# A change to a kernel

A Trainium2 kernel in raw Bass. Each change is traced through the code before it is run; then its result is given, and at the end why.

## The inputs

From the reference program:

~~~python
D_MODEL = 1024
BATCH = 1
SEQ = 256
DEPTH = 2
N_A_LAYERS = DEPTH // 2
N_B_LAYERS = DEPTH - N_A_LAYERS
D_FF = 4 * D_MODEL
NORM_EPS = 1e-6
CHUNK = 128
SGU_WIDTH = D_MODEL
SGU_GROUPS = 8
SGU_GROUP_DIM = SGU_WIDTH // SGU_GROUPS
N_HEADS = 16
N_KV_HEADS = 4
HEADS_PER_GROUP = N_HEADS // N_KV_HEADS
HEAD_DIM = D_MODEL // N_HEADS
CMP_BLOCK = 32
CMP_STRIDE = 16
CMP_HIDDEN = 4 * HEAD_DIM
SEL_BLOCK = 64
N_SELECT = 16
WINDOW = 512
Q_BLOCK = 16
N_BRANCH = 3
FORCE_SCORE = 1e4
DEPTH_2 = 1
GRID_W = 64
CTX_LEN = 256
D_MIX = D_MODEL
GLA_WIDTH = D_MIX // 2
GLA_HEADS = 4
GLA_DV = GLA_WIDTH // GLA_HEADS
GLA_DK = GLA_DV // 2
GLA_QK = GLA_HEADS * GLA_DK
GLA_LOWRANK = 16
GLA_TAU = 16.0
GLA_CHUNK = 64
SC_WIDTH = D_MIX - GLA_WIDTH
D_FF_2 = 2816
EPS = 1e-6
COL_K = 0
COL_V = COL_K + GLA_QK
COL_AF = COL_V + GLA_WIDTH
COL_AB = COL_AF + GLA_LOWRANK
COL_Q = COL_AB + GLA_LOWRANK
COL_OG = COL_Q + GLA_QK
COL_SB = COL_OG + GLA_WIDTH
COL_SC = COL_SB + SC_WIDTH
def setup_inputs(seed=0):
    out = dict(first_inputs(seed))
    for name, value in second_inputs(seed + 1).items():
        if name != "x":
            out[name + "_2"] = value
    return out
def setup_inputs(seed=0):
    import zlib
    import numpy as np
    out = dict(_drawn_inputs(seed))
    spreads = {}
    factors = {'a_ln_b': 3.484,
     'cmp_b1': 5.343,
     'cmp_b2': 3.077,
     'ctx_2': 3.372,
     'b_ada_2': 4.681,
     'g_post_mix_2': 3.356,
     'g_post_ffn_2': 3.361,
     'b_af_2': 5.338,
     'b_ab_2': 5.387,
     'g_head_2': 8.0,
     'b_sc_2': 32.502,
     'b_cf_2': 8.0}
    for name, (base, spread) in spreads.items():
        noise = np.random.default_rng([zlib.crc32(name.encode()), seed]).standard_normal(out[name].shape)
        drawn = base * np.exp(spread * noise) if base else spread * noise
        out[name] = jnp.asarray(drawn.astype(out[name].dtype))
    for name, factor in factors.items():
        out[name] = (out[name] * factor).astype(out[name].dtype)
    return out
~~~

## The kernel

This version passes the check below. Parts that the changes do not touch are left out, as marked.

~~~python
import concourse.bass as bass
from concourse import mybir
F32 = mybir.dt.float32
F32R = mybir.dt.float32r
BF16 = mybir.dt.bfloat16
I8 = mybir.dt.int8
ALU = mybir.AluOpType
ACT = mybir.ActivationFunctionType
AX = mybir.AxisListType
P = 128
T = 256
D = 1024
# ... lines 13 to 19 left out
MIDS = (6, 4, 5)
# ... lines 21 to 24 left out
class Plan:
    def __init__(self):
        self.src, self.kind, self.order = [], [], []
        self.nm, self.na, self.ab, self.um = [], [], [], []
        self.width = []
        self.parts = []
        self.bank = []
        self.turn = 0
    def restart(self):
        self.turn = 0
# ... lines 35 to 49 stand in the diff
        self.kind.append("A")
        self.order.append(len(self.na) - 1)
        self.parts.append(len(src) if isinstance(src, list) else 1)
        self.src.append(src)
    def last_use(self, bank, before=None):
        n = len(self.bank) if before is None else before
        return max([v + 1 for v in range(n) if self.bank[v] == bank], default=0)
def cols(w, c0, n=256):
    return w.rearrange("(k p) n -> p k n", p=P)[:, :, c0:c0 + n]
def rows(w, r0, n=2):
    return w.rearrange("(k p) n -> p k n", p=P)[:, r0:r0 + n, :]
def build(nc, I, out, upto="ffn2"):
# ... lines 62 to 64 left out
    pl = Plan()
# ... lines 66 to 101 left out
    def ada_loads(n):
        for _ in range(n):
            ada_load()
    ada_loads(4)
    if has("gmlp"):
        M_V, M_U, M_AO = [], [], []
        for j in range(12):
            ada_loads([0, 0, 4, 1, 1, 1, 1, 0, 4, 1, 0, 0][j])
            if j < 4:
                wv = I["a_w_in"][0].rearrange("(k p) n -> p k n", p=P)
                M_V.append(pl.m(wv[:, 4 * (j // 2):4 * (j // 2) + 4, 1024 + 512 * (j % 2):1536 + 512 * (j % 2)], 2 * (j // 2)))
                if j >= 2:
                    pl.bank[-2:] = V_BANKS[j - 2]
                pl.turn = 2
            elif j < 8:
                M_U.append(pl.m(cols(I["a_w_in"][0], 256 * (j - 4))))
            else:
                M_AO.append(pl.m(rows(I["a_w_out"][0], 2 * (j - 8)), 0))
# ... lines 120 to 125 left out
    def ffn_loads(f):
        pl.restart()
        win, wout = I["ff_w_in"][f], I["ff_w_out"][f]
        M_FF[f] = pl.m(cols(win, 0))
        pl.m(cols(win, 256))
        for c in range(16):
            pl.m(rows(wout, 2 * c), 0)
            ada_loads(FF_ADA[f][c])
            if c < 14:
                pl.m(cols(win, 256 * (c + 2)))
    if has("ffn0"):
        ffn_loads(0)
    if has("attn"):
        pl.restart()
        kv_cols = lambda j: cols(I["kv_w"], 256 * j)
# ... lines 141 to 144 left out
        q_cols = [(cols(I["b_w_in"][0], 256 * c), 1, CH) for c in range(4)]
        for n, (src, mids, width) in enumerate([(kv_cols(j), 1, CH) for j in (4, 3, 5)] + q_cols[0:1] +
                                               [(rows(I["cmp_w1"][j], 8 * c, 8), 0, CH) for j in range(2) for c in range(2)] +
                                               q_cols[1:2] + [(cols(I["b_w_in"][0], 1024, 48), 1, 384)] + q_cols[2:4]):
            ada_loads(1 if n < 4 or n >= 8 else 0)
            if n == 10:
                pl.turn += 2
            late.append(pl.m(src, mids, width))
# ... lines 153 to 158 left out
    if has("gla"):
        pl.restart()
# ... lines 161 to 168 stand in the diff
        M_SB = [pl.m(cols(w2, 1568 + 256 * j)) for j in range(2)]
        M_OG = [pl.m(cols(w2, 1056 + 256 * j)) for j in range(2)]
        WO_ORDER = (2, 3, 0, 1)
        M_WO = [pl.m(rows(I["w_out_2"][0], 2 * j), 0) for j in WO_ORDER]
        ada_loads(4)
        O_BANKS, MS_BANKS = [5, 6], [7, pl.bank[pl.um[M_OG[1]]]]
    if has("ffn2"):
# ... lines 176 to 179 left out
        M_UP[0], M_GA[0] = pl.m(cols(wup, 0), 0), pl.m(cols(wup, FF2), 0)
        for c in range(CF):
            if c + 1 < CF:
                M_UP[c + 1] = pl.m(cols(wup, 256 * (c + 1)), 0)
                M_GA[c + 1] = pl.m(cols(wup, FF2 + 256 * (c + 1)), 0)
# ... lines 185 to 202 left out
    hh, hl = hcat[:, :, 0, :], hcat[:, :, 1, :]
    oK = take(16384)
    gcat = sb("gcat", [P, KT, 2, T], F32R, oK)
    gh, gl = gcat[:, :, 0, :], gcat[:, :, 1, :]
# ... lines 207 to 310 left out
    WIN = NG * NC
# ... lines 312 to 314 left out
    qk = r("qk", [P, 4, T])
    kctx = r("kctx", [P, 2, T])
    vx = r("vx", [P, 2, 512])
    vctx = r("vctx", [P, 2, 512])
# ... lines 319 to 342 left out
    ct = rS("ct", [P, 4, T])
    sct = rS("sct", [P, 4, T])
    eb = rS("eb", [P, 2, 4, T])
    ebs = [eb[:, 0, :, :], eb[:, 1, :, :], eb_c[:, :, :], vctx[:, :, :].rearrange("p a (b t) -> p (a b) t", t=T)]
# ... lines 347 to 357 left out
    banks = nc.alloc_psum_tensor("bank", [P, 8 * 512], F32)
    ps = [banks[:, 512 * i:512 * i + 512] for i in range(8)]
    sems = {}
    def sem(name):
        if name not in sems:
            sems[name] = nc.alloc_semaphore(name)
        return sems[name]
    raw_full = [sem(f"raw_full{i}") for i in range(RAW)]
    s_hi, s_lo, s_mm = sem("hi_ready"), sem("lo_ready"), sem("chunk_multiplied")
    s_ada, s_mac, s_sum = sem("ada_multiplied"), sem("ada_added"), sem("ada_partitions_summed")
    s_row, s_col, s_read, s_mod = sem("ada_rows_copied"), sem("ada_columns_ready"), sem("ada_columns_read"), sem("mod_ready")
    s_mid = sem("mid_evacuated")
# ... lines 370 to 408 left out
                                       sem("pairs_evacuated"), sem("pairs_split"))
    s_pcm, s_one = sem("cmp_weights_zeroed"), sem("ones_beside_values")
# ... lines 411 to 416 stand in the diff
    s_B, s_qe, s_qi = sem("decays_cumulated"), sem("state_decays"), sem("q_for_states")
    s_D, s_Ex, s_E, s_lev, s_A = (sem("level_differences"), sem("level_decays"), sem("level_operands"),
                                  sem("level_multiplied"), sem("attention_filled"))
    s_ctm, s_cva = sem("conv_input_gated"), sem("conv_middle_tap")
# ... lines 421 to 459 left out
    with block:
# ... lines 461 to 464 left out
        def _(sp):
# ... lines 466 to 503 left out
        def _(act):
# ... lines 505 to 536 left out
            def hi(m):
                full(act, pl.nm[m])
                if m >= SPL:
                    act.wait_ge(s_mm, m - SPL + 1)
                w = pl.width[m]
                act.activation(whi[:, m % SPL, 0:w], raw[:, pl.nm[m] % RAW, 0:w], ACT.Copy).then_inc(s_hi, 1)
            def splits(upto_m):
                while split_next[0] < min(upto_m, NM):
                    hi(split_next[0])
                    split_next[0] += 1
            def ada_row(b):
# ... lines 548 to 550 left out
                act.activation(stage[:, :], ps[ADA_BANK][:, :], ACT.Copy).then_inc(s_row, 1)
            def gain_row(u, half):
# ... lines 553 to 555 left out
                act.activation(gain[:, 512 * half:512 * half + 512], ps[GAIN_BANKS[u][half]][:, :], ACT.Copy).then_inc(s_gain, 1)
            n_v = [0]
            def root_of(sums, tt):
                n_v[0] += 1
                act.wait_ge(s_v, n_v[0])
                act.activation(root[:, tt:tt + 1], sums[:, tt, 1:2], ACT.Sqrt, scale=0.25 / D, bias=sv[:, 0, tt:tt + 1])\
# ... lines 562 to 564 left out
            def y_squares(u, m, tt):
                for i in (2 * tt, 2 * tt + 1):
                    if i < 3:
                        act.wait_ge(s_yb, 3 * u + i + 1)
                    else:
                        act.wait_ge(s_mm, m + 1)
# ... lines 571 to 596 left out
            def modulate(o, c, shift, transposed, banks=X_BANKS, kts=range(KT)):
                act.wait_ge(s_mod, mods_done(S0X if shift == S0 and kts[0] == 0 else S2 if shift == CTX else shift))
                for kt in kts:
# ... lines 600 to 603 left out
                    act.activation(t32[:, kt, :], ps[banks[kt // 2]][:, T * (kt % 2):T * (kt % 2) + T], ACT.Identity,
                                   scale=coef[:, c, kt:kt + 1], bias=mod[:, shift, kt:kt + 1])\
# ... lines 606 to 617 left out
            if has("gmlp"):
                for j in range(2):
                    m = M_V[2 + j]
                    act.wait_ge(s_mm, m + 1)
                    for tt in range(2):
                        act.activation(v_tm[:, tt, 512 * j:512 * j + 512], ps[V_BANKS[j][tt]][:, :], ACT.Gelu_apprx_tanh).then_inc(s_mid, 1)
                    splits(m + 4)
                for j in range(4):
# ... lines 626 to 628 left out
                    act.wait_ge(s_mm, m + 1)
                    act.activation(u_fm[:, 2 * j:2 * j + 2, :], ps[pl.bank[pl.um[m]]][:, :].rearrange("p (k t) -> p k t", t=T),
                                   ACT.Gelu_apprx_tanh).then_inc(s_mid, 1)
# ... lines 632 to 645 left out
            def ffn(f, u):
                m0, c0 = M_FF[f], 16 * f
                u0 = pl.um[m0]
                def epi(c):
                    m = m0 + (2 * c - 1 if c else 0)
                    act.wait_ge(s_mm, m + 1)
# ... lines 652 to 654 left out
                    act.activation(fr[:, :], ps[pl.bank[u0 + c]][:, :], ACT.Relu).then_inc(s_mid, 1)
                    act.wait_ge(s_mid, u0 + c + 1)
# ... lines 657 to 697 left out
            if has("attn"):
# ... lines 699 to 702 left out
                def mid_of(m):
                    return ps[pl.bank[pl.um[m]]]
                def evac(m, dst, view):
                    act.wait_ge(s_mm, m + 1)
                    act.activation(dst, view(mid_of(m)), ACT.Copy).then_inc(s_mid, 1)
                two = lambda b: b[:, :].rearrange("p (k t) -> p k t", k=2)
                act.wait_ge(s_h, 32)
                for j, (m, fm_) in enumerate(((M_KC, kc_fm), (M_VC, vc_fm))):
                    evac(m, fm_[:, :, :], two)
                    splits(m + 4)
                    act.wait_ge(s_mid, pl.um[m] + 1)
# ... lines 714 to 717 left out
                for m, fm_, to in ((M_KS, ks_fm, kc[:, :, NCP:NCP + T]), (M_KW, kw_fm, kw[:, :, :])):
                    evac(m, fm_[:, :, :], two)
                    splits(m + 4)
                    act.wait_ge(s_mid, pl.um[m] + 1)
# ... lines 722 to 730 left out
                evac(M_Q[0], qT[:, 0:2, :], two)
                splits(M_CW[1][1] + 1)
                for j in range(2):
                    act.wait_ge(s_mm, M_CW[j][1] + 1)
                    act.activation(ht[:, j, :], ps[j][0:WIN, 0:T], ACT.Copy).then_inc(s_ht, 1)
                    splits((M_GT, M_Q[2])[j] + 1)
                evac(M_Q[1], qT[:, 2:4, :], two)
# ... lines 738 to 744 left out
                evac(M_Q[2], qT[:, 4:6, :], two)
                act.wait_ge(s_gtT, 1)
                act.activation(gate[:, :, :], ps[4][:, 0:96].rearrange("p (t n) -> p t n", t=2), ACT.Exp, scale=-1.0).then_inc(s_gexp, 1)
                splits(M_BO[1] + 1)
                def exps(h):
                    p, hp = h // 2, h % 2
                    if hp == 0:
                        act.wait_ge(s_cx, p + 1)
                        c_ = pcm[:, p % 2, :, :, 0:NCP]
                        act.activation(c_, c_, ACT.Exp, scale=HD ** -0.5)
                    act.wait_ge(s_nb, h + 1)
                    for qt in range(2):
                        for br in range(2):
                            c = 2 * qt + br
                            p_ = pp[p % 2][:, hp, part(qt, br)]
                            ins = act.activation(p_, p_, ACT.Exp, bias=nb[:, p % 2, hp, c:c + 1], scale=HD ** -0.5)
                    ins.then_inc(s_exp, 1)
                def copy_head(h):
# ... lines 763 to 766 left out
                    act.activation(pts[:, hp, 0:512], ps[4][:, :], ACT.Copy).then_inc(s_Tev, 1)
# ... lines 768 to 770 left out
                    act.activation(pts[:, hp, 512:512 + n], ps[5][:, 0:n], ACT.Copy).then_inc(s_Tev, 1)
                def high(p):
# ... lines 773 to 775 left out
                    act.activation(hh[:, p, :].rearrange("p (t n) -> p t n", t=2), turned(p), ACT.Copy).then_inc(s_oev, 1)
                exps(0)
                exps(1)
                evac(M_Q[3], qT[:, 6:8, :], two)
# ... lines 780 to 804 left out
            if has("gla"):
                modulate(6, A_N8, S2, (s_xT, 16))
                splits(M_K2 + 3)
                two = lambda b: b[:, :].rearrange("p (k t) -> p k t", k=2)
                def evac2(m, which, dst, func=ACT.Copy, scale=1.0, view=two):
                    if which == 0:
                        act.wait_ge(s_mm, m + 1)
                    act.activation(dst, view(ps[pl.bank[pl.um[m] + which]]), func, scale=scale).then_inc(s_mid, 1)
# ... lines 813 to 827 stand in the diff
                for b in range(4):
                    ins = act.activation(lt[b], ps[b][:, :], ACT.Abs)
                link(ins)
                for b in range(4):
                    ins = act.activation(lt[b], lt[b], ACT.Exp, scale=-1.0)
                link(ins)
# ... lines 834 to 841 stand in the diff
                    act.activation(wc[:, tt, :], ps[tt][:, :], ACT.Exp, scale=1.0 / 16).then_inc(s_wc, 1)
                act.wait_ge(s_B, 1)
                act.activation(qi[:, 0:2, :], bx[:, 0:2, :], ACT.Exp, scale=1.0 / 16)
                for j in range(2):
                    ins = act.activation(qi[:, 2 + j, :], bx[:, 2 + j, :], ACT.Exp, bias=tot[:, j:j + 1], scale=-1.0 / 16)
                ins.then_inc(s_qe, 1)
                def decays(l):
                    act.wait_ge(s_D, l + 1)
                    act.activation(ebs[l % 4], ebs[l % 4], ACT.Exp, scale=1.0 / 16).then_inc(s_Ex, 1)
                def first_fill(n):
                    act.wait_ge(s_lev, n + 1)
                    for par in range(2):
                        src = ps[2 * (n % 2) + par][:, :].rearrange("p (c i) -> p c i", i=P)
                        dst = (a_x if n == 1 else a_d)[:, par, :, :, :].rearrange("p t g i -> p (t g) i")
# ... lines 856 to 872 stand in the diff
                                         bias=vec[:, C_BSC + k:C_BSC + k + 1])
                ins.then_inc(s_cva, 1)
# ... lines 875 to 882 stand in the diff
                act.activation(cvh, sct[:, :, :], ACT.Copy).then_inc(s_cvh, 1)
                evac2(M_OG[1], 0, og[:, 2:4, :], func=ACT.Silu)
                splits(M_WO[0] + 3)
                act.wait_ge(s_o4, 1)
                for b in range(2):
                    ins = act.activation(o2[:, 2 * b:2 * b + 2, :], two(ps[O_BANKS[b]]), ACT.Square)
                ins.then_inc(s_o2, 1)
                act.wait_ge(s_ms4, 1)
                for b in range(2):
                    act.activation(n4[:, 2 * b:2 * b + 2, :], two(ps[MS_BANKS[b]]), ACT.Ln, bias=eps[:, 0:1], scale=D / P)\
                       .then_inc(s_l4, 1)
                act.wait_ge(s_l4, 2)
                act.activation(r4[:, :, :], n4[:, :, :], ACT.Exp, scale=-0.5).then_inc(s_r4, 1)
                use_roots()
                splits(M_WO[3] + 2)
                gain_row(U_GLA, 0)
                gain_row(U_GLA, 1)
                end_of_stage(U_GLA, M_WO[3])
            if has("ffn2"):
# ... lines 902 to 904 left out
                def conv_epi(c):
                    act.wait_ge(s_mm, M_UP[c] + 1)
# ... lines 907 to 910 left out
                    act.activation(ut[:, :, :], bank[:, :].rearrange("p (k t) -> p k t", t=T), ACT.Copy)
                    for k in range(2):
                        b_, w_ = C_BCF + 2 * c + k, C_WCF + 22 * 4 + 2 * c + k
                        ins = act.activation(cvt[:, k, :], bank[:, T * k:T * k + T], ACT.Identity,
                                             bias=vec[:, b_:b_ + 1], scale=vec[:, w_:w_ + 1])
# ... lines 916 to 923 left out
                    act.activation(chi[:, c % 2, :], fa[:, :, :].rearrange("p k t -> p (k t)"), ACT.Copy).then_inc(s_chi, 1)
# ... lines 925 to 932 left out
        def _(dve):
# ... lines 934 to 975 left out
            def splits(upto_m):
                while split_next[0] < min(upto_m, NM):
                    n = next_load[0]
                    if pl.kind[n] == "M":
                        lo(pl.order[n])
                        split_next[0] += 1
                    elif not on_pe(pl.ab[pl.order[n]]):
                        mac(pl.order[n])
                    next_load[0] += 1
# ... lines 985 to 1124 left out
            if has("gmlp"):
                splits(M_U[2] + 1)
                dve.wait_ge(s_mid, pl.um[M_V[3]] + 2)
# ... lines 1128 to 1149 left out
                dve.wait_ge(s_mid, pl.um[M_U[3]] + 1)
                dve.wait_ge(s_mm, M_U[3] + 1)
                for b in range(4):
# ... lines 1153 to 1159 left out
                    dve.tensor_tensor(hl[:, q, :], h32[:, q, :], hh[:, q, :], ALU.subtract).then_inc(s_oa, 1)
# ... lines 1161 to 1166 left out
            def ffn(f, u, gain_of):
                m0, c0 = M_FF[f], 16 * f
                mid0 = pl.um[m0]
                def epi(c):
                    dve.wait_ge(s_mid, mid0 + c + 1)
                    if c >= 3:
                        dve.wait_ge(s_mm, m0 + 2 * (c - 3) + 3)
# ... lines 1174 to 1177 left out
                for c in range(16):
# ... lines 1179 to 1198 left out
                    if c in CTX_STEPS and f == 1 and has("gla"):
                        b = CTX_STEPS.index(c)
                        split_h(5, gh, gl, range(2 * b, 2 * b + 2))
# ... lines 1202 to 1205 left out
            if has("ffn0"):
                update_x(U_GMLP, 1, late=S0B)
                split_h(1, hh, hl)
                splits(M_FF[0] + 3)
                ffn(0, U_FF0, G_N3)
            if has("attn"):
                update_x(U_FF0, 2, G1A)
                split_h(2, gh, gl)
                splits(M_KC + 3)
                split_h(3, hh, hl)
                splits(M_VW + 1)
                mods(S2X)
                def compress(j):
                    dve.wait_ge(s_bsh[j], 64)
                    if j:
                        dve.wait_ge(s_mm, M_VW + 1)
                    high, low = (bw[j][:, 16 * WIN * i:16 * WIN * i + 16 * WIN].rearrange("p (i w) -> p i w", w=WIN) for i in range(2))
                    for half in range(2):
                        src = bsh[j][:, :, 16 * half:16 * half + 240].rearrange("p g (c i two) -> p i g c two", c=NC, two=2)[:, :, :, :, 0]
# ... lines 1225 to 1289 left out
                def low(p):
                    dve.wait_ge(s_oev, p + 1)
                    r_ = lambda a: a[:, p, :].rearrange("p (t n) -> p t n", t=2)
                    dve.tensor_tensor(r_(hl), turned(p), r_(hh), ALU.subtract).then_inc(s_oh, 1)
# ... lines 1294 to 1318 left out
            if has("ffn1"):
                update_x(U_ATT, 3, S1B)
                split_h(4, hh, hl)
                splits(M_FF[1] + 3)
                ffn(1, U_FF1, G_N7)
# ... lines 1324 to 1330 stand in the diff
                      gx[:, 2:4, :].rearrange("p k t -> p (k t)")]
                for b in range(4):
# ... lines 1333 to 1339 stand in the diff
                    n = T if j < 2 else T - 1
                    ins = dve.tensor_tensor_scan(bx[:, j, T - n:T], one1[:, 0:n], gx[:, j, 0:n], 0.0, ALU.mult, ALU.add)
# ... lines 1342 to 1353 stand in the diff
                def fill(n):
                    dve.wait_ge(s_lev, n + 1)
                    dve.wait_ge(s_A, n)
                    for par in range(2):
                        src = ps[2 * (n % 2) + par][:, :].rearrange("p (c i) -> p c i", i=P)
                        dst = a_d[:, par, :, :, :].rearrange("p t g i -> p (t g) i")
                        mask = lmask[:, n - 2:n - 1, :].broadcast_to([P, 4, P])
                        ins = dve.copy_predicated(dst, mask, src)
                    ins.then_inc(s_A, 1)
                    dve.wait_ge(s_A, n + 1)
                row = lambda a, k: a[:, k, :].rearrange("p (r w) -> p r w", w=64)
                tap = lambda w, k: vec[:, C_WSC + 4 * w + k:C_WSC + 4 * w + k + 1]
                def conv(step):
                    if step < 3:
                        dve.wait_ge(s_cva, 1)
                        w, to, frm = ((0, slice(1, 64), slice(0, 63)), (2, slice(0, 63), slice(1, 64)))[step - 1]
                        for k in range(4):
                            ins = dve.scalar_tensor_tensor(out=row(sct, k)[:, :, to], in0=row(ct, k)[:, :, frm], scalar=tap(w, k),
                                                           in1=row(sct, k)[:, :, to], op0=ALU.mult, op1=ALU.add)
                        link(ins)
                    else:
# ... lines 1375 to 1400 stand in the diff
                dve.tensor_tensor(cvl, sct[:, :, :], cvh, ALU.subtract).then_inc(s_cv, 1)
                splits(M_WO[0] + 3)
# ... lines 1403 to 1417 left out
                link(dve.tensor_copy(hh[:, 0:4, :], o4[:, :, :]))
                dve.tensor_tensor(hl[:, 0:4, :], o4[:, :, :], hh[:, 0:4, :], ALU.subtract).then_inc(s_gs, 1)
                gain_diag(U_GLA, G_N10)
                splits(M_WO[3] + 2)
            if has("ffn2"):
                update_x(U_GLA, 5)
                split_h(7, hh, hl)
# ... lines 1425 to 1428 left out
                def conv_epi(c):
                    dve.wait_ge(s_ue, c + 1)
                    for n, (dr, dc) in enumerate(TAPS):
# ... lines 1432 to 1445 left out
                    dve.wait_ge(s_mm, M_GA[c] + 1)
# ... lines 1447 to 1462 left out
        def _(pe):
# ... lines 1464 to 1502 left out
            def keep_warm(n, bank):
                for _ in range(n):
# ... lines 1505 to 1537 left out
            def feature_major(m, bank, ah, al, between=None):
# ... lines 1539 to 1549 left out
            def token_major(m, bank, ah, al, between=None):
                wh, wl = w_of(m)
                w = wh.shape[2]
                for tt in range(2):
                    dst = bank[:, w * tt:w * tt + w]
                    t = slice(tt * P, tt * P + P)
                    for kt in range(KT):
                        if tt and kt == 3 and between is not None:
                            between()
                        pe.matmul(dst, ah[:, kt, t], wh[:, kt, :], start=kt == 0, stop=False)
                        pe.matmul(dst, ah[:, kt, t], wl[:, kt, :], start=False, stop=False)
                        mm = pe.matmul(dst, al[:, kt, t], wh[:, kt, :], start=False, stop=kt == KT - 1)
                return mm
# ... lines 1563 to 1580 left out
            def split_ready(m):
                pe.wait_ge(s_lo, m + 1)
            def mid_free(u):
                if pl.last_use(pl.bank[u], u):
                    pe.wait_ge(s_mid, pl.last_use(pl.bank[u], u))
            def linear_mid(m, ah, al, tm=False, o=None, between=None):
                u = pl.um[m]
                split_ready(m)
                mid_free(u)
                bank = ps[pl.bank[u]]
                if o is not None:
                    mm = first_product(m, bank, ah, al, o, tm)
                elif tm:
                    mm = token_major(m, bank, ah, al)
                else:
                    mm = feature_major(m, bank, ah, al, between)
                mm.then_inc(s_mm, 1)
# ... lines 1598 to 1618 left out
            def rows_onto_y(m, ah, al, first=False):
# ... lines 1620 to 1622 left out
                mm.then_inc(s_mm, 1)
            def last_rows_onto_y(m, ah, al):
# ... lines 1625 to 1627 left out
                mm.then_inc(s_mm, 1)
            def end_of_y(m, r0, r1, between, then):
# ... lines 1630 to 1635 left out
                tile_onto_y(m, *r0, 1).then_inc(s_mm, 1)
                last_tile_onto_y(m + 1, *r1, 1).then_inc(s_mm, 1)
            def h_rows(k0):
                return (lambda k, s: hh[:, k0 + k, s]), (lambda k, s: hl[:, k0 + k, s])
            def ffn(f, o, u, meanwhile=dummies, first=lambda: None):
# ... lines 1641 to 1652 left out
                for c in range(15):
# ... lines 1654 to 1660 left out
                    if c >= 13:
                        pe.wait_ge(s_mid, u0 + c)
# ... lines 1663 to 1701 left out
            def v_tile(j, tt, ready=None, between=None):
# ... lines 1703 to 1716 left out
                if tt:
                    mm.then_inc(s_mm, 1)
            if has("gmlp"):
# ... lines 1720 to 1758 left out
                pe.wait_ge(s_mid, pl.um[M_U[3]] + 1)
# ... lines 1760 to 1775 left out
            if has("attn"):
# ... lines 1777 to 1787 left out
                for j in range(2):
                    pe.wait_ge(s_blk, j + 1)
                    for c in range(2):
# ... lines 1791 to 1793 left out
                        for i in range(8):
                            k = (8 * c + i) * WIN
                            ah, al = bw[j][:, k:k + P], bw[j][:, 16 * WIN + k:16 * WIN + k + P]
                            pe.matmul(ps[j][:, 0:T], ah, wh[:, i, :], start=c == 0 and i == 0, stop=False)
                            pe.matmul(ps[j][:, 0:T], ah, wl[:, i, :], start=False, stop=False)
                            mm = pe.matmul(ps[j][:, 0:T], al, wh[:, i, :], start=False, stop=c == 1 and i == 7)
                        mm.then_inc(s_mm, 1)
                linear_mid(M_Q[1], hh, hl)
# ... lines 1802 to 1806 left out
                u = pl.um[M_GT]
                split_ready(M_GT)
                mid_free(u)
                wh, wl = w_of(M_GT)
                for kt in range(KT):
                    dst = ps[pl.bank[u]][0:48, 0:T]
                    pe.matmul(dst, wh[:, kt, :], hh[:, kt, :], start=kt == 0, stop=False)
                    pe.matmul(dst, wh[:, kt, :], hl[:, kt, :], start=False, stop=False)
                    mm = pe.matmul(dst, wl[:, kt, :], hh[:, kt, :], start=False, stop=kt == KT - 1)
                mm.then_inc(s_mm, 1)
# ... lines 1817 to 1826 left out
                linear_mid(M_Q[2], hh, hl)
                pe.wait_ge(s_mid, pl.um[M_GT] + 1)
# ... lines 1829 to 1833 left out
                def scores(p):
                    if p:
                        pe.wait_ge(s_Sev, 2 * p)
                    if p % 2 == 0:
                        pe.wait_ge(s_mid, pl.um[M_Q[p // 2]] + 1)
# ... lines 1839 to 1853 left out
                def turn(h):
# ... lines 1855 to 1858 left out
                    else:
                        pe.wait_ge(s_gexp, 1)
                        pe.wait_ge(s_mid, pl.um[M_Q[2]] + 1)
# ... lines 1862 to 1891 left out
                linear_mid(M_Q[3], hh, hl)
                for p in range(NPAIR):
                    if p:
                        values(2 * p - 1)
                    turn(2 * p)
# ... lines 1897 to 1901 left out
                    turn(2 * p + 1)
                    if p == 0:
                        pe.wait_ge(s_mid, pl.um[M_Q[3]] + 1)
# ... lines 1905 to 1924 left out
            if has("gla"):
# ... lines 1926 to 1928 left out
                split_ready(M_K2)
                token_major(M_K2, ps[pl.bank[pl.um[M_K2]]], gh, gl, lambda: x_transposes(4, 1))
                ada_bank_free(G2B)
                first_product(M_K2, ps[pl.bank[pl.um[M_K2] + 1]], hh, hl, 6).then_inc(s_mm, 1)
                def linear_two(m, tm):
                    split_ready(m)
                    for i, (ah, al_, t_) in enumerate(((hh, hl, tm[0]), (gh, gl, tm[1]))):
                        u = pl.um[m] + i
                        mid_free(u)
                        bank = ps[pl.bank[u]]
                        if t_:
                            mm = token_major(m, bank, ah, al_)
# ... lines 1941 to 1950 stand in the diff
                for tt in range(2):
                    pe.matmul(ps[tt][:, :], alc[:, P * tt:P * tt + P], wab[:, :], start=True, stop=True)
                for j in range(4):
# ... lines 1954 to 1960 stand in the diff
                pe.matmul(ps[0][:, 0:T], trif[:, :], gc[:, 0, 0:T], start=True, stop=False)
                pe.matmul(ps[0][:, 0:T], ones, gc[:, 1, 0:T], start=False, stop=True)
                pe.matmul(ps[1][:, 0:T], trif[:, :], gc[:, 1, 0:T], start=True, stop=True)
# ... lines 1964 to 1970 stand in the diff
                    for h in range(GHD):
                        dst = ps[2][64 * (h % 2):64 * (h % 2) + 64, 256 * f + P * (h // 2):256 * f + P * (h // 2) + P]
                        for tt in range(2):
                            mm = pe.matmul(dst, wc[:, tt, 256 * f + 64 * h:256 * f + 64 * h + 64], vctx[:, tt, P * h:P * h + P],
                                           start=tt == 0, stop=tt == 1)
                mm.then_inc(s_st, 1)
                def level(n):
                    if n == 0:
                        op = qk[:, :, :]
                    else:
                        if n == 1:
                            pe.wait_ge(s_ste, 1)
                        pe.wait_ge(s_E, n)
                        op = ebs[(n - 1) % 4]
                    if n >= 2:
                        pe.wait_ge(s_A, n - 1)
                    for jt in range(2):
                        it = 1 - jt if n == 1 else jt
                        for h in range(GHD):
                            b = slice(64 * (h % 2), 64 * (h % 2) + 64)
                            c = 2 * jt + h // 2
# ... lines 1992 to 2002 stand in the diff
                pe.wait_ge(s_mid, pl.um[M_OG[0]] + 1)
                for h in range(GHD):
# ... lines 2005 to 2008 left out
                    for it in range(2):
                        for jt in range(2):
                            a_ = (a_d if it == jt else a_x)[:, h % 2, jt, h // 2, :]
                            mm = pe.matmul(o[:, P * it:P * it + P], vx[:, jt, P * h:P * h + P], a_, start=False, stop=it + jt == 2)
                mm.then_inc(s_o4, 1)
                pe.wait_ge(s_o2, 1)
                pe.wait_ge(s_mid, pl.um[M_OG[1]] + 1)
# ... lines 2016 to 2019 left out
                for j in range(2):
                    rows_onto_y(M_WO[j], (lambda k, s, j=j: cvh[:, 2 * j + k, s]), (lambda k, s, j=j: cvl[:, 2 * j + k, s]), first=j == 0)
# ... lines 2022 to 2025 left out
                end_of_y(M_WO[2], h_rows(2 * WO_ORDER[2]), h_rows(2 * WO_ORDER[3]), gains, lambda: None)
            if has("ffn2"):
# ... lines 2028 to 2032 left out
                def up(m, bank, o=None):
                    split_ready(m)
                    if o is None:
                        feature_major(m, ps[bank], hh, hl).then_inc(s_mm, 1)
                    else:
                        first_product(m, ps[bank], hh, hl, o).then_inc(s_mm, 1)
# ... lines 2039 to 2065 left out
        def _(pool):
# ... lines 2067 to 2072 left out
            pool.affine_select(out=ident[:, :], in_=ident[:, :], compare_op=ALU.not_equal, fill=1.0, base=0,
# ... lines 2074 to 2081 left out
            if has("gmlp"):
                pool.wait_ge(s_wTc, 2)
                pool.affine_select(out=wT[:, :, :], in_=wT[:, :, :], compare_op=ALU.is_ge, fill=0.0, base=0,
                                   pattern=[[0, 8], [1, P]], channel_multiplier=-1).then_inc(s_wT, 1)
            if has("attn"):
                pool.wait_ge(s_mm, M_FF[0] + 32)
# ... lines 2088 to 2090 left out
                pool.affine_select(out=cmask[:, :], in_=cmask[:, :], compare_op=ALU.is_ge, fill=NEG, base=P,
                                   pattern=[[-1, T]], channel_multiplier=1).then_inc(s_asm, 1)
                for m_, keep, fill in ((cmm, 0.0, NEG), (cm01, 1.0, 0.0)):
                    link(pool.memset(m_[:, :, :], keep))
                    pool.affine_select(out=m_[:, :, :], in_=m_[:, :, :], compare_op=ALU.is_ge, fill=fill, base=-31,
                                       pattern=[[P, 2], [-16, NCP]], channel_multiplier=1).then_inc(s_asm, 1)
            if has("gla"):
                pool.wait_ge(s_mm, M_FF[1] + 1)
                pool.memset(wab[:, :], 0.0).then_inc(s_wz, 1)
                pool.wait_ge(s_wz, 1)
                for tri, cm in ((trif, 1), (trib, -1)):
                    link(pool.memset(tri[:, :], 1.0))
                    pool.affine_select(out=tri[:, :], in_=tri[:, :], compare_op=ALU.is_ge, fill=0.0, base=-1,
                                       pattern=[[-cm, P]], channel_multiplier=cm).then_inc(s_gm3, 1)
                link(pool.memset(lmask[:, :, :], 1.0))
                for n in range(7):
                    s = 64 >> n
                    v = lmask[:, n, :].rearrange("p (b a e) -> p b a e", a=2, e=s)
                    link(pool.affine_select(out=v, in_=v, compare_op=ALU.is_ge, fill=0.0, base=-s,
                                            pattern=[[-2 * s, P // (2 * s)], [s, 2], [0, s]], channel_multiplier=1))
                    ins = pool.affine_select(out=v, in_=v, compare_op=ALU.is_ge, fill=0.0, base=2 * s - 1,
# ... lines 2112 to 2115 left out
                pool.wait_ge(s_mm, M_FF[1] + 32)
                pool.wait_ge(s_gm3, 3)
                for n, a in enumerate((alx, alc)):
# ... lines 2119 to 2121 left out
                for l in range(8):
# ... lines 2123 to 2131 left out
                    fm_, bm = fw[:, :, :, s - 1:s].broadcast_to(shape), bw_[:, :, :, s:s + 1].broadcast_to(shape)
                    left, right = slice(0, s), slice(s, 2 * s)
                    pool.tensor_tensor(eq[:, :, :, right], fw[:, :, :, right], fm_, ALU.subtract)
# ... lines 2135 to 2143 stand in the diff
                pool.tensor_tensor(qi_, qi_, q_, ALU.mult).then_inc(s_qi, 1)
_INS = ["x", "c", "ada_w", "ada_b", "norm_g", "a_w_in", "a_ln_g", "a_ln_b", "a_w_s", "a_b_s", "a_w_out", "kv_ada_w",
# ... lines 2146 to 2166 left out
~~~

## The check

Each version is built for the chip and then run in the instruction-level simulator with its race detector on. The run must end, and the outputs must be finite and agree with the reference within bounds. A version can fail by a data race, a semaphore race, a deadlock, NaN or inf, wrong values, a read of memory that it has not written, or a refusal by the build. The simulator fills memory that was never written with NaN and refuses most reads of bytes that still belong to an earlier tile. The race detector takes semaphore waits and drains, with what follows from them, as order. Queue order serves between TensorE's matmuls and transposes, except in the row-tile case below; on another engine it does not order a compute instruction's write after an earlier compute instruction's read, whatever the distance. It also counts as data races, when nothing orders them, two engines on one PSUM bank and 32-partition quadrant, reads included; two matmuls from different row tiles of one tiling mode into one bank and quadrant; and two Pool instructions in which different Q7 cores both read or both write the same 16 partitions, the cores being counted from each operand's start partition. A wait on an engine's compute instruction covers its earlier compute instructions. Most reads of SBUF or PSUM bytes last written under another tensor's name are refused, padding included.

## Change 1, to the kernel above

~~~diff
--- before.py
+++ after.py
@@ -35,15 +35,18 @@
     def m(self, src, mids=1, width=CH):
         self.nm.append(len(self.src))
         self.um.append(len(self.bank))
-        for _ in range(mids):
-            self.bank.append(MIDS[self.turn % 3])
-            self.turn += 1
+        self.mids(mids)
         self.kind.append("M")
         self.order.append(len(self.nm) - 1)
         self.width.append(width)
         self.parts.append(1)
         self.src.append(src)
         return len(self.nm) - 1
+    def mids(self, n):
+        for _ in range(n):
+            self.bank.append(MIDS[self.turn % 3])
+            self.turn += 1
+        return len(self.bank) - n
     def a(self, src, b):
         self.na.append(len(self.src))
         self.ab.append(b)
@@ -161,8 +164,10 @@
         w2 = I["w_in_2"][0]
         M_K2 = pl.m(cols(w2, 0), 2)
         pl.bank[-1] = ADA_BANK
-        M_V2 = [pl.m(cols(w2, 256 + 256 * j), 2) for j in range(2)]
         M_AL = pl.m(cols(w2, 768, 128), 2, 1024)
+        M_V2 = [pl.m(cols(w2, 256 + 256 * j), 0) for j in range(2)]
+        V2_CTX = pl.mids(2)
+        V2_X = pl.mids(2)
         M_Q2 = pl.m(cols(w2, 800))
         M_SC = [pl.m(cols(w2, 2080 + 256 * j)) for j in range(2)]
         M_SX = [pl.m(cols(w2, 2592 + 256 * j)) for j in range(2)]
@@ -411,6 +416,7 @@
     s_ctx, s_sqc, s_cn, s_cT = sem("ctx_loaded"), sem("ctx_squares"), sem("ctx_normed"), sem("ctx_transposed")
     s_wz, s_wab, s_gm3 = sem("gate_weights_zeroed"), sem("gate_weights_loaded"), sem("gla_masks_ready")
     s_al1 = sem("ones_below_low_ranks")
+    s_vc2 = sem("context_values_multiplied")
     s_gp, s_la, s_g = sem("gates_multiplied"), sem("gates_logged"), sem("log_decays_ready")
     s_cum, s_wc, s_kd, s_st, s_ste = (sem("decays_summed"), sem("decays_to_end"), sem("ctx_keys_decayed"),
                                       sem("states_multiplied"), sem("states_ready"))
@@ -813,15 +819,12 @@
                 evac2(M_K2, 0, kctx[:, :, :])
                 evac2(M_K2, 1, qk[:, 2:4, :])
                 splits(M_K2 + 4)
-                for j in range(2):
-                    evac2(M_V2[j], 0, vx[:, :, 256 * j:256 * j + 256])
-                    evac2(M_V2[j], 1, vctx[:, :, 256 * j:256 * j + 256])
-                    splits(M_V2[j] + 4)
                 evac2(M_AL, 0, alx[0:32, :], view=lambda b: b[0:32, 0:T])
                 evac2(M_AL, 1, alc[0:32, :], view=lambda b: b[0:32, 0:T])
                 splits(M_AL + 4)
-                evac2(M_Q2, 0, qk[:, 0:2, :], scale=0.125)
-                splits(M_Q2 + 4)
+                for j in range(2):
+                    act.wait_ge(s_vc2, j + 1)
+                    act.activation(vctx[:, :, 256 * j:256 * j + 256], two(ps[pl.bank[V2_CTX + j]]), ACT.Copy).then_inc(s_mid, 1)
                 act.wait_ge(s_gp, 1)
                 lt = [wc[:, 0, :], wc[:, 1, :], bx[:, 0:2, :].rearrange("p k t -> p (k t)"),
                       bx[:, 2:4, :].rearrange("p k t -> p (k t)")]
@@ -834,8 +837,9 @@
                 for b in range(4):
                     act.activation(lt[b], lt[b], ACT.Ln, bias=one1[:, 0:1], scale=1.0).then_inc(s_la, 1)
                 for j in range(2):
-                    evac2(M_SC[j], 0, sct[:, 2 * j:2 * j + 2, :])
-                    splits(M_SC[j] + 4)
+                    act.wait_ge(s_mm, M_V2[j] + 1)
+                    act.activation(vx[:, :, 256 * j:256 * j + 256], two(ps[pl.bank[V2_X + j]]), ACT.Copy).then_inc(s_mid, 1)
+                    splits(M_V2[j] + 4)
                 act.wait_ge(s_cum, 1)
                 act.wait_ge(s_g, 2)
                 for tt in range(2):
@@ -856,17 +860,27 @@
                         ins = act.activation(dst, src, ACT.Copy)
                     ins.then_inc(s_A, 1)
                 decays(0)
-                evac2(M_SX[0], 0, ct[:, 0:2, :])
-                splits(M_SX[0] + 4)
+                evac2(M_Q2, 0, qk[:, 0:2, :], scale=0.125)
+                splits(M_Q2 + 4)
                 act.wait_ge(s_st, 1)
                 act.activation(st[:, :, :, :], ps[2][:, :].rearrange("p (a b c) -> p a b c", a=2, b=2), ACT.Copy).then_inc(s_ste, 1)
                 decays(1)
+                decays(2)
+                evac2(M_SC[0], 0, sct[:, 0:2, :])
                 first_fill(0)
-                decays(2)
+                splits(M_SC[0] + 4)
+                decays(3)
+                first_fill(1)
+                evac2(M_SC[1], 0, sct[:, 2:4, :])
+                splits(M_SC[1] + 4)
+                decays(4)
+                evac2(M_SX[0], 0, ct[:, 0:2, :])
+                splits(M_SX[0] + 4)
+                decays(5)
+                decays(6)
                 evac2(M_SX[1], 0, ct[:, 2:4, :])
                 splits(M_SX[1] + 4)
-                first_fill(1)
-                decays(3)
+                decays(7)
                 act.wait_ge(s_ctm, 1)
                 for k in range(4):
                     ins = act.activation(sct[:, k, :], ct[:, k, :], ACT.Identity, scale=vec[:, C_WSC + 4 + k:C_WSC + 5 + k],
@@ -875,8 +889,6 @@
                 for j in range(2):
                     evac2(M_SB[j], 0, sbt[:, 2 * j:2 * j + 2, :])
                     splits(M_SB[j] + 4)
-                    decays(2 * j + 4)
-                    decays(2 * j + 5)
                 evac2(M_OG[0], 0, og[:, 0:2, :], func=ACT.Silu)
                 splits(M_OG[0] + 4)
                 act.wait_ge(s_cm, 1)
@@ -1324,7 +1336,7 @@
             if has("gla"):
                 update_x(U_FF1, 4, S2B)
                 split_h(6, hh, hl)
-                splits(M_Q2 + 4)
+                splits(M_Q2 + 1)
                 lt = [wc[:, 0, :], wc[:, 1, :], bx[:, 0:2, :].rearrange("p k t -> p (k t)"),
                       bx[:, 2:4, :].rearrange("p k t -> p (k t)")]
                 gt = [gc[:, 0, :], gc[:, 1, :], gx[:, 0:2, :].rearrange("p k t -> p (k t)"),
@@ -1333,7 +1345,6 @@
                     dve.wait_ge(s_la, b + 1)
                     dve.scalar_tensor_tensor(out=gt[b], in0=ps[b][:, :], scalar=0.0, in1=lt[b], op0=ALU.min, op1=ALU.subtract)\
                        .then_inc(s_g, 1)
-                splits(M_SC[0] + 4)
                 dve.wait_ge(s_g, 4)
                 link(dve.memset(bx[:, 2:4, 0:1], 0.0))
                 for j in range(4):
@@ -1342,12 +1353,13 @@
                 link(ins)
                 link(dve.tensor_tensor(tot[:, :], bx[:, 2:4, T - 1], gx[:, 2:4, T - 1], ALU.add))
                 dve.tensor_scalar(tot[:, :], tot[:, :], 1.0 / 16, None, ALU.mult).then_inc(s_B, 1)
+                splits(M_SC[0] + 1)
                 for tt in range(2):
                     dve.wait_ge(s_wc, tt + 1)
                     w_ = wc[:, tt, :].rearrange("p (f n) -> p f n", f=2)
                     ins = dve.tensor_tensor(w_, w_, kctx[:, tt:tt + 1, :].broadcast_to([P, 2, T]), ALU.mult)
                 ins.then_inc(s_kd, 1)
-                splits(M_SC[1] + 4)
+                splits(M_SC[1] + 1)
                 def operands(l):
                     dve.wait_ge(s_Ex, l + 1)
                     dve.tensor_tensor(ebs[l % 4], ebs[l % 4], qk[:, :, :], ALU.mult).then_inc(s_E, 1)
@@ -1375,26 +1387,29 @@
                         dve.wait_ge(s_mid, pl.um[M_SB[1]] + 1)
                         dve.tensor_tensor(sct[:, :, :], sct[:, :, :], sbt[:, :, :], ALU.mult).then_inc(s_cm, 1)
                 operands(0)
+                splits(M_SX[0] + 1)
                 operands(1)
-                splits(M_SX[0] + 4)
                 operands(2)
+                splits(M_SX[1] + 1)
+                operands(3)
                 dve.wait_ge(s_gm3, 3)
                 fill(2)
-                operands(3)
-                splits(M_SX[1] + 4)
+                splits(M_SB[0] + 1)
                 fill(3)
+                operands(4)
+                splits(M_SB[1] + 1)
                 fill(4)
-                operands(4)
+                operands(5)
+                operands(6)
+                splits(M_OG[0] + 1)
+                fill(5)
+                operands(7)
                 conv(1)
-                operands(5)
-                splits(M_SB[0] + 4)
-                operands(6)
-                fill(5)
+                splits(M_OG[1] + 1)
                 fill(6)
-                operands(7)
                 conv(2)
-                splits(M_SB[1] + 4)
                 conv(3)
+                splits(M_WO[0] + 1)
                 fill(7)
                 fill(8)
                 dve.wait_ge(s_cvh, 1)
@@ -1941,10 +1956,13 @@
                         else:
                             mm = feature_major(m, bank, ah, al_)
                     mm.then_inc(s_mm, 1)
+                def values_of(j, u, ah, al_):
+                    split_ready(M_V2[j])
+                    mid_free(u)
+                    return token_major(M_V2[j], ps[pl.bank[u]], ah, al_)
+                linear_two(M_AL, (False, False))
                 for j in range(2):
-                    linear_two(M_V2[j], (True, True))
-                linear_two(M_AL, (False, False))
-                linear_mid(M_Q2, hh, hl)
+                    values_of(j, V2_CTX + j, gh, gl).then_inc(s_vc2, 1)
                 pe.wait_ge(s_mid, pl.um[M_AL] + 2)
                 pe.wait_ge(s_wab, 64)
                 pe.wait_ge(s_al1, 2)
@@ -1954,7 +1972,7 @@
                     mm = pe.matmul(ps[2 + j // 2][:, T * (j % 2):T * (j % 2) + T], wab[:, P * j:P * j + P], alx[:, :], start=True, stop=True)
                 mm.then_inc(s_gp, 1)
                 for j in range(2):
-                    linear_mid(M_SC[j], hh, hl)
+                    values_of(j, V2_X + j, hh, hl).then_inc(s_mm, 1)
                 pe.wait_ge(s_gm3, 2)
                 pe.wait_ge(s_g, 2)
                 ones = one1[:, 0:P]
@@ -1964,7 +1982,7 @@
                 pe.matmul(ps[0][:, T:512], trib[:, :], gc[:, 0, T:512], start=True, stop=True)
                 pe.matmul(ps[1][:, T:512], trib[:, :], gc[:, 1, T:512], start=True, stop=False)
                 pe.matmul(ps[1][:, T:512], ones, gc[:, 0, T:512], start=False, stop=True).then_inc(s_cum, 1)
-                linear_mid(M_SX[0], hh, hl)
+                linear_mid(M_Q2, hh, hl)
                 pe.wait_ge(s_kd, 1)
                 pe.wait_ge(s_g, 4)
                 for f in range(2):
@@ -1992,11 +2010,13 @@
                             mm = pe.matmul(ps[2 * (n % 2) + h % 2][:, P * c:P * c + P], op[b, 2 + h // 2, P * jt:P * jt + P],
                                            op[b, h // 2, P * it:P * it + P], start=True, stop=True)
                     mm.then_inc(s_lev, 1)
-                level(0)
-                for n, m in enumerate((M_SX[1], *M_SB, M_OG[0])):
+                for m, levels in ((M_SC[0], (0, 1)), (M_SC[1], (2, 3)), (M_SX[0], (4,)), (M_SX[1], (5,)), (M_SB[0], (6,)),
+                                  (M_SB[1], (7, 8)), (M_OG[0], ())):
                     linear_mid(m, hh, hl)
-                    level(2 * n + 1)
-                    level(2 * n + 2)
+                    if m == M_SC[0]:
+                        pe.wait_ge(s_mid, pl.um[M_Q2] + 1)
+                    for n in levels:
+                        level(n)
                 linear_mid(M_OG[1], hh, hl)
                 pe.wait_ge(s_qi, 1)
                 pe.wait_ge(s_A, 9)
@@ -2135,9 +2155,8 @@
                     pool.tensor_tensor(ek[:, :, :, left], fm_, fw[:, :, :, left], ALU.subtract)
                     pool.tensor_tensor(eq[:, :, :, left], bm, bw_[:, :, :, left], ALU.subtract)
                     pool.tensor_tensor(ek[:, :, :, right], bw_[:, :, :, right], bm, ALU.subtract).then_inc(s_D, 1)
-                    if l == 3:
-                        pool.wait_ge(s_mid, pl.um[M_SX[1]] + 1)
-                        pool.tensor_tensor(ct[:, :, :], ct[:, :, :], sct[:, :, :], ALU.mult).then_inc(s_ctm, 1)
+                pool.wait_ge(s_mid, pl.um[M_SX[1]] + 1)
+                pool.tensor_tensor(ct[:, :, :], ct[:, :, :], sct[:, :, :], ALU.mult).then_inc(s_ctm, 1)
                 pool.wait_ge(s_qe, 1)
                 q_ = qk[:, 0:2, :].rearrange("p (a k) t -> p a k t", a=1).broadcast_to([P, 2, 2, T])
                 qi_ = qi[:, :, :].rearrange("p (a k) t -> p a k t", a=2)
~~~

### Trace

1. The hunks in order.
- `Plan.m` hands bank assignment to a new `mids(n)`, which returns the first mid index.
- GLA plan: `M_AL` comes before `M_V2`. `M_V2` takes 0 mids, and `V2_CTX` and `V2_X` take 2 each.
- New semaphore `s_vc2`.
- ACT front: AL evacuated first, then `vctx` on `s_vc2`. The Q2 evacuation is removed here.
- ACT after the gate logs: `vx` evacuated instead of `sct`.
- ACT level part: `decays(0)`, then the Q2 evacuation, then `sct`, `ct`, fills and decays interleaved. The decays inside the SB loop are gone.
- DVE: smaller `splits` bounds, and `operands`, `fill` and `conv` reordered.
- PE: AL, context values, gates, x values, cumulation, Q2, states, then SC0 to OG0 interleaved with levels 0 to 8.
- Pool: the `ct` product with `s_ctm` moves behind all eight levels.

2. Banks. With u0 as K2's first mid, `turn` starts at 0. K2 takes 6 and 4, and the second is overwritten by `ADA_BANK`. AL takes 5,6 (u0+2,3); V2_CTX 4,5 (u0+4,5); V2_X 6,4 (u0+6,7); Q2 5 (u0+8); SC 6,4; SX 5,6; SB 4,5; OG 6,4. The total matches the old one, so `O_BANKS` 5,6 and the OG1 bank in `MS_BANKS` keep their values.

3. Does the `s_mid` count follow this order? ACT increments for K2 twice, AL twice, `vctx` twice, `vx` twice, then Q2, SC0, SC1, SX0, SX1, SB0, SB1, OG0, OG1. That is u0 to u0+16 in index order. `mid_free` then gives: CTX1 on bank 5 waits u0+3 (AL first half), X0 on bank 6 waits u0+4, X1 on bank 4 waits u0+5, Q2 on bank 5 waits u0+6, SC0 waits u0+7. Each is produced before the PE needs it. `um[M_V2[j]]` now names V2_CTX for both, but the printed users take `V2_CTX + j` and `V2_X + j`.

4. `s_mm` order. Weight indices are K2, AL=K2+1, V2 = +2,+3, Q2 = +4, SC = +5,+6, SX = +7,+8. The PE increments `s_mm` for AL, then for V2 only at the x products, then for Q2, SC0 and onward. The context products increment `s_vc2`, so a V2 weight slot is released only after its second use. This agrees with the constants in `hi`.

5. Front end and gates. Could `vctx` be read too early by the states? The PE's Q2 `mid_free` waits `s_mid` u0+6, which covers both `vctx` copies, and the states come after it. Gates need `s_mid` at `um[M_AL] + 2` = u0+4, reached by ACT before its `s_vc2` waits. No cycle arises: the context products wait only for low halves of V2, which DVE's `splits(M_Q2 + 1)` makes, and for u0+3. Cumulation overwrites ps[0] and ps[1] after `s_g` 2, which follows both ACT's and DVE's reads of them.

6. Level banks. Level 0 writes ps[0] and ps[1], last read by ACT's `wc` exponentials. The PE has waited `s_kd`, which follows `s_wc` 2. Level 1 writes ps[2] and ps[3] behind `s_ste`. Levels 2 to 8 wait `s_A` n-1 and `s_E` n as before. A middle one, level 4 after SX0, needs `s_A` 3 and `s_E` 4. DVE issues `operands(3)` before `fill(2)`, so both arrive. The last, level 8, needs `s_A` 7 and `s_E` 8; `operands(7)` and `fill(6)` precede `fill(7)`, and `splits(M_OG[1] + 1)` between them waits for nothing later than the SB products at a three- or four-slot depth. The constant `SPL` is left out.

7. Pool product. `ct` times `sct` waits `um[M_SX[1]] + 1`, which covers both `sct` evacuations and `ct`. ACT awaits `s_ctm` after `decays(7)`, and the eight Pool levels do not need it. Closed on the printed lines; the Pool loop's own waits are left out.

8. The moved Q2 evacuation. It writes `qk[:, 0:2, :]`. Readers are PE level 0, DVE `operands(l)` and Pool's `q_`. The PE has a new line, `pe.wait_ge(s_mid, pl.um[M_Q2] + 1)`, before level 0. Pool reads it after waiting for SX1's mid, which is later. DVE is the remaining reader: `dve.wait_ge(s_Ex, l + 1)` and then `dve.tensor_tensor(ebs[l % 4], ebs[l % 4], qk[:, :, :], ALU.mult)`.

9. What does `s_Ex >= 1` cover? In the old order Q2 was evacuated before every decay, so it covered `qk` in full. Now ACT issues `decays(0)`, which increments `s_Ex` to 1, and only then `evac2(M_Q2, 0, qk[:, 0:2, :], scale=0.125)`. A wait on a compute instruction covers the engine's earlier compute instructions, not the next, so trip l=0 has no order with this write from `s_Ex`.

10. Does another DVE wait supply it? Before `operands(0)` stands `splits(M_SC[1] + 1)`. Its last `lo` needs the high half of SC1=K2+6. ACT made that in `splits(M_V2[1] + 4)`, which runs through index K2+6 ahead of `s_cum`, so before the Q2 evacuation. A slot wait on `s_mm` could at most show Q2 multiplied, not evacuated. `s_wc` and `s_B` both lie earlier. `s_gm3` and `fill(2)` come after. The first DVE wait reaching past the evacuation is `splits(M_SX[0] + 1)`, whose high half is made in ACT's `splits(M_Q2 + 4)`; it comes after `operands(0)`. Thus l=1 and later are covered and l=0 is not.

11. Could the Pool's unseen waits close it? `decays(0)` waits `s_D` 1, so Pool's level 0 could not wait for the Q2 mid without blocking ACT ahead of the very evacuation. No left-out Pool line can order it and still run. Nor does the PE help: its wait for Q2's mid is returned to DVE only through `s_lev` or through `s_mm` of SC1, neither of which DVE awaits before `operands(0)`.

12. Forecast. Banks, mid counts and the level pipeline hold up in the printed lines. The fault is DVE reading `qk[:, 0:2, :]` in `operands(0)` with nothing ordering it against ACT's Q2 write. It is present on every schedule. If the read runs ahead it would also take stale or unwritten bytes, but the unordered pair is the finding that does not depend on timing. A data race is expected.

Verdict before the run: it fails with a data race (chance of passing: 7 in 100).

### Result

The version failed with a data race.

~~~text
RaceCondition: Single-core race (core 0)
WRITE(qk_136) without proper synchronization with prior op READ(qk_136) which is DVE instruction #814, but this WRITE is only synchronized with DVE instructions through #809.
Prior Instruction I-3848 : DVE TensorTensor wait:S[level_decays]>=1 out=[dt.float32@eb_164_set:[[2048, 128], [1, 1024]]] in=[dt.float32@eb_164_set:[[2048, 128], [1, 1024]], dt.float32@qk_136_set:[[1024, 128], [1, 1024]]] op=AluOpType.mult  update:S[level_operands]++1
Current Instruction I-1853 : ACT Activation wait:S[chunk_multiplied]>=100 out=[dt.float32@qk_136_set:[[1024, 128], [1, 512]]] in=[dt.float32@bank_set+2560:[[4096, 128], [1, 512]], 0, 0.125, 0] func=ActivationFunctionType.Copy  update:S[mid_evacuated]++1
~~~

## Trying a fix

Steps 9 and 10 found this fault. The pair is `operands(0)`, waiting only for `level_decays` 1, against the Q2 evacuation of `qk[:, 0:2, :]`, waiting for `chunk_multiplied` 100. DVE must wait for Q2's mid before `operands(0)`; later trips inherit that order.

~~~diff
--- before.py
+++ after.py
@@ -1387,4 +1387,5 @@
                         dve.wait_ge(s_mid, pl.um[M_SB[1]] + 1)
                         dve.tensor_tensor(sct[:, :, :], sct[:, :, :], sbt[:, :, :], ALU.mult).then_inc(s_cm, 1)
+                dve.wait_ge(s_mid, pl.um[M_Q2] + 1)
                 operands(0)
                 splits(M_SX[0] + 1)
~~~

The count `um[M_Q2] + 1` is reached exactly by the Q2 evacuation, so `operands(0)` then reads both halves of `qk` after their writes. ACT reaches that evacuation after `decays(0)`, and the PE product needs Q2's low half, which DVE split before the gates, and the cumulation, which needs only `s_g`. No printed wait closes a cycle. The remaining risk is a reused level buffer or split slot in a left-out line. Chance of passing: 83 in 100.

The patched version passed the check.

The run confirms that one DVE wait before `operands(0)` clears the check; the patched version was not run on a chip. It cures the fault and gives up only running the first product ahead of the Q2 copy, which the data forbids. Moving that copy back before `decays(0)` would be another place, untried. The forecast's "which needs only `s_g`" is false: the PE also waits for `s_gm3` 2 before the cumulation.

## Why change 1 failed

The check says that a wait on an engine's compute instruction covers its earlier compute instructions. It gives no order with an instruction that the engine issues later. Before the change, ACT's queue put the Q2 evacuation ahead of every decay. A chip is exposed too. The Trainium skill's "Trainium Architecture — The Big Picture" says engines run independently and unsynchronised access to the same memory is a real hazard. `operands(0)` could multiply by old bytes.

The trace in hindsight. The forecast was right, by the real cause. Step 9 decided it, and steps 10 and 11 excluded other orderings. The recount agrees: `M_SC[1]` is K2+6, `splits(M_V2[1] + 4)` ends at K2+6, and `splits(M_Q2 + 4)` reaches K2+7, which is `M_SX[0]`. The banks and the mid thresholds also hold.

Step 6 guessed a slot depth because `SPL` is not printed, step 7 left the Pool waits open, and step 10 rested on the left-out body of `lo`. The patched version keeps those parts, so its pass settles these doubts for the checker only. The message shows the read running first, which step 12 left conditional. No second fault showed.

To carry over. When an evacuation is moved behind an instruction whose semaphore used to cover it, list every reader of the evacuated buffer on each engine and check the first trip's wait separately. Later trips may be covered by waits that the first does not have.
